# A change to a kernel

A Trainium2 kernel in raw Bass. Each change is traced through the code before it is run; then its result is given, and at the end why.

## The inputs

From the reference program:

~~~python
D_MODEL = 1024
BATCH = 1
SEQ = 256
DEPTH = 2
HEAD_DIM = 64
ROPE_THETA = 10000.0
NORM_EPS = 1e-6
NEG_INF = -1e30
D_FF = 4 * D_MODEL
Q_BLOCK = 128
MAX_POS_OFFSET = 4096
MLA_HEADS = 8
MLA_Q_RANK = 384
MLA_KV_RANK = 256
MLA_NOPE = 64
MLA_ROPE = 32
MLA_V = 64
DIL_CONFIGS = ((128, 1), (512, 4), (2048, 16))
DIL_GROUPS = len(DIL_CONFIGS)
DIL_HEADS = 4
DIFF_HEADS = 4
DIFF_DIM = 64
MOBA_HEADS = 8
MOBA_BLOCK = 256
MOBA_TOPK = 3
MOBA_Q_CHUNK = 32
N_EVEN = (DEPTH + 1) // 2
N_ODD = DEPTH // 2
EVEN_IN = MLA_Q_RANK + MLA_KV_RANK + MLA_ROPE + 3 * DIL_GROUPS * DIL_HEADS * HEAD_DIM
EVEN_OUT = MLA_HEADS * MLA_V + DIL_HEADS * HEAD_DIM
ODD_IN = 3 * DIFF_HEADS * 2 * DIFF_DIM + 3 * MOBA_HEADS * HEAD_DIM
ODD_OUT = DIFF_HEADS * 2 * DIFF_DIM + MOBA_HEADS * HEAD_DIM
GRID_W = 64
CTX_LEN = 256
N_EVEN_2 = (DEPTH + 1) // 2
N_ODD_2 = DEPTH // 2
C_HYENA = D_MODEL // 2
C_NA = D_MODEL - C_HYENA
NA_HEAD_DIM = 32
NA_HEADS = C_NA // NA_HEAD_DIM
NA_WIN_R = 8
def setup_inputs(seed=0):
    out = dict(first_inputs(seed))
    for name, value in second_inputs(seed + 1).items():
        if name != "x":
            out[name + "_2"] = value
    return out
def setup_inputs(seed=0):
    import zlib
    import numpy as np
    out = dict(_drawn_inputs(seed))
    spreads = {}
    factors = {'mla_q_lat_norm': 3.303,
     'mla_q_norm': 2.969,
     'mla_k_norm': 2.714,
     'dil_q_norm': 4.504,
     'dil_k_norm': 3.349,
     'diff_k_norm': 4.126,
     'moba_q_norm': 3.867,
     'moba_k_norm': 4.651,
     'hy_short_b_2': 2.991,
     'hy_f_freq_2': 4.273,
     'na_rpb_2': 8.479,
     'final_g_2': 8.3,
     'b_router_2': 2.951}
    for name, (base, spread) in spreads.items():
        noise = np.random.default_rng([zlib.crc32(name.encode()), seed]).standard_normal(out[name].shape)
        drawn = base * np.exp(spread * noise) if base else spread * noise
        out[name] = __import__('jax').numpy.asarray(drawn.astype(out[name].dtype))
    for name, factor in factors.items():
        out[name] = (out[name] * factor).astype(out[name].dtype)
    return out
~~~

## The kernel

This version passes the check below. Parts that the changes do not touch are left out, as marked.

~~~python
from collections import Counter
from contextlib import ExitStack, nullcontext
from dataclasses import dataclass
import numpy as np
import concourse.bass as bass
from concourse import mybir
F32 = mybir.dt.float32
F32R = mybir.dt.float32r
BF16 = mybir.dt.bfloat16
I32 = mybir.dt.int32
ALU = mybir.AluOpType
ACT = mybir.ActivationFunctionType
# ... lines 13 to 37 left out
def pack_tables_2():
# ... lines 39 to 60 left out
    fk = []
    for time in (tt, (512 - tt) % 512):
# ... lines 63 to 65 left out
        fk.append(np.concatenate([re, im0, re2], 1))
    out["k_fk"] = np.concatenate(fk, 0).astype(f)
# ... lines 68 to 78 left out
TILES = {"ada": 48, "win0": 6, "uq": 2, "ukv": 2, "out0": 2, "mlp0": 16, "mlp1": 16, "win1": 6, "out2": 2, "win2": 6,
         "out4": 2, "ffn": 17, "out6": 2, "moe": 168, "fk": 1, "fu": 1, "gm": 1, "bias": 2, "cs": 1}
def cut(name, t):
    if name in ("ada", "win0", "win1", "win2"):
        n = t % 12 if name == "ada" else t
# ... lines 84 to 92 left out
    if name == "ffn":
# ... lines 94 to 97 left out
    return {"fk": (0, 4, 0, 640), "fu": (0, 2, 0, 512), "gm": (0, 4, 0, 256), "bias": (0, 2, 2048 * t, 2048),
            "cs": (0, 2, 0, 768)}[name]
def weight(v, name, t):
    if name == "ada":
# ... lines 102 to 107 left out
    if name == "ffn":
# ... lines 109 to 113 left out
    named = {"win0": "even_w_in", "win1": "odd_w_in", "win2": "w_in_2", "out0": "even_w_out", "out2": "odd_w_out",
# ... lines 115 to 117 left out
    return v[{"fk": "k_fk", "fu": "k_fu", "gm": "k_g", "bias": "na_bias", "cs": "k_cs"}[name]]
# ... lines 119 to 155 left out
class Engine:
    def __init__(self, e, own):
        self.e, self.own, self.n, self.c, self.seen = e, own, 0, Counter(), {}
    def wait_ge(self, sem, value):
        if self.seen.get(sem.name, 0) < value:
            self.seen[sem.name] = value
            self.e.wait_ge(sem, value)
# ... lines 163 to 173 left out
class Signals:
# ... lines 175 to 179 left out
    def __getitem__(self, name):
        name = SHARED.get(name, name)
# ... lines 182 to 184 left out
    def sig(self, name, *key, by=1):
        home = SHARED.get(name, name)
# ... lines 187 to 190 left out
    def at(self, name, *key):
        return self[name], self.counted[name, key] if self.counted else 1
# ... lines 193 to 197 left out
class Plan:
# ... lines 199 to 201 left out
        self.sig, self.at, self.land, self.total = self.s.sig, self.s.at, self.s.land, self.s.total
# ... lines 203 to 299 left out
    def tables(self):
        self.accs = {}
        self.ada_of = []
        self.col_at, self.row_at = {}, {}
        cols = rows = 0
        for q in range(48):
            layer, j = q // 12, q % 12
            self.accs[q] = []
            for i in range(2 if layer == 2 and j < 4 else 1):
                self.accs[q].append(len(self.ada_of))
                self.ada_of.append((q, i))
                if j // 2 in (2, 5):
                    rows += 1
                    self.row_at[layer, j] = rows
                else:
                    cols += 1
                    self.col_at[layer, j, i] = cols
        loads = [("ada", q) for q in range(4)]
        for j in range(6):
# ... lines 319 to 331 stand in the diff
        self.load_at = {what: i for i, what in enumerate(loads)}
    def among(self, name, tiles, every, adas):
        adas, out = list(adas), []
        for i, t in enumerate(tiles):
# ... lines 336 to 341 stand in the diff
        return self.ring[i][:, 0:nk * nn].rearrange("p (k n) -> p k n", k=nk)
    def loaded(self, what):
        i = self.load_at[what]
        return self.s[f"ring{i % NSLOT}"], 16 * (i // NSLOT + 1)
    def stages(self):
        sc, xn, XN, HT = self.sc, self.xn, self.XN, self.HT
        self.U = U = v3(sc[:, 0:6144], 2)
        self.KV = KV = v3(sc[:, 6144:8192], 2)
        self.Q = v3(sc[:, 8192:9728], 2)
        self.QT = QT = v3(sc[:, 9728:11776], 8)
        self.KT = KT = v3(sc[:, 11776:13824], 8)
        self.QT2 = QT2 = v3(sc[:, 13824:15360], 6)
        self.KT2 = KT2 = v3(sc[:, 15360:16896], 6)
        self.TMP0 = [sc[:, 16896 + 384 * i:17280 + 384 * i] for i in range(4)]
        self.SQT0 = [sc[:, 18432 + 768 * i:19200 + 768 * i] for i in range(2)]
        self.KF = U[:, :, 672:1440]
        self.SQM = [U[:, i, 0:384] for i in range(2)]
        self.dil = dil = Heads("dil", [U[:, i, 1440:2208] for i in range(2)], [xn[:, 0:1536], sc[:, 18432:19968]],
                               [(0, 1), (2, 3)], [(4, 5)], 1)
        every = self.MASKB.rearrange("p (g s n) -> p g s n", g=3, s=2)[:, :, 1, :]
        for h in range(4):
            pt = v3(dil.PT[h % 2], 6)
            for b in range(2):
# ... lines 365 to 370 left out
                for g in range(3):
                    i = 4 * g + h
                    r0 = 64 * (i % 2)
                    scores.append((QT2[r0:r0 + 64, i // 2, 128 * b:128 * b + 128], KT2[r0:r0 + 64, i // 2, 0:w], w * g, w,
# ... lines 375 to 402 left out
        for h in range(4):
            pt = v3(odd.PT[h % 2], 2)
            for b in range(2):
                w = 128 * (b + 1)
                for m in range(2):
# ... lines 408 to 411 left out
                    odd.job(h, scores, w, [128 * k for k in range(b + 1)] if m else [],
                            pt[:, 0:b + 1, 128 * b:128 * b + 128], kind="second" if m else "first")
            odd.heads.append(Head(h, [U[:, kb, 1024 + 128 * h:1152 + 128 * h] for kb in range(2)], pt, 6 + h % 2,
# ... lines 415 to 510 left out
class Heads:
# ... lines 512 to 515 left out
    def job(self, h, scores, cols, blocks, view, kind="plain"):
        self.jobs.append(Job(h, scores, cols, blocks, view, kind, len(self.turned)))
        if blocks:
            self.turned.append(len(self.jobs) - 1)
            self.of[h] = self.of.get(h, []) + [len(self.jobs) - 1]
# ... lines 521 to 527 left out
    def rows(self, h, per, dv, v, pt, banks, dst, both):
        self.heads.append(Head(len(self.heads), v, pt, banks[(h // per) % len(banks)], self.groups, h % per == 0,
# ... lines 530 to 538 left out
def pool_seed(p, upto):
    while p.pool.c["tile"] < upto:
        q = p.pool.c["tile"]
        p.pool.c["tile"] += 1
        layer, j = q // 12, q % 12
        bias = p.a["ada_b" if layer < 2 else "b_ada_2"][layer % 2:layer % 2 + 1, 512 * j:512 * j + 512]
        for n in p.accs[q]:
            if n >= 4:
                p.pool.wait_ge(*p.at("summed", n - 4))
            p.pool.link(p.pool.e.memset(p.ACC[n % 4], 0.0))
            p.pool.e.dma_start(p.ACC[n % 4][0:1, :], bias).then_inc(*p.land(f"bias{n % 4}"))
def dve_products(p, count, upto):
    e = p.dve.e
    while count and p.dve.c["tile"] < upto:
        q, at = p.dve.c["tile"], p.dve.c["product"]
        accs = p.accs[q]
        k, i = at // len(accs), at % len(accs)
        n = accs[i]
        if at == 0:
            p.dve.wait_ge(*p.loaded(("ada", q)))
            p.dve.wait_ge(*p.at("silu"))
        if k == 0:
            p.dve.wait_ge(p.s[f"bias{n % 4}"], 16 * (n // 4 + 1))
        col = (p.C1 if q < 24 else p.C2) if i == 0 else p.CC
        t = p.tile(("ada", q), 8, 512)
        ins = e.scalar_tensor_tensor(out=p.ACC[n % 4], in0=t[:, k, :], scalar=col[:, k:k + 1], in1=p.ACC[n % 4],
                                     op0=ALU.mult, op1=ALU.add)
        if k == 7:
            ins.then_inc(*p.sig("acc", n))
        elif len(accs) == 1:
            p.dve.link(ins)
        elif i == 1:
            p.dve.link(ins)
        p.dve.c["product"] += 1
        if p.dve.c["product"] == 8 * len(accs):
            p.dve.c["tile"] += 1
            p.dve.c["product"] = 0
        count -= 1
def moved(p, n):
    q, i = p.ada_of[n]
    return ("gate", n) if q % 12 // 2 in (2, 5) else ("col", n)
def pe_sums(p, upto):
    e = p.pe.e
    while p.pe.c["tile"] < upto:
        q = p.pe.c["tile"]
        p.pe.c["tile"] += 1
        for i, n in enumerate(p.accs[q]):
            p.pe.wait_ge(*p.at("acc", n))
            p.pe.wait_ge(*p.at("ones"))
            if n and i == 0:
                p.pe.wait_ge(*p.at(*moved(p, n - 1)))
            b = p.ACC[n % 4]
            if moved(p, n)[0] == "gate":
                e.matmul(p.bank[7], p.ONES, b, start=True, stop=True).then_inc(*p.sig("summed", n))
                continue
            for c in range(4):
                ins = e.matmul(p.bank[7][:, 504 + 4 * i + c:505 + 4 * i + c], b[:, 128 * c:128 * c + 128], p.ONES[:, 0:1],
                               start=True, stop=True)
            ins.then_inc(*p.sig("summed", n))
def dve_columns(p, upto):
    e = p.dve.e
    while p.dve.c["moved"] < upto:
        q = p.dve.c["moved"]
        p.dve.c["moved"] += 1
        layer, j = q // 12, q % 12
        which, half = j // 2, j % 2
        for i, n in enumerate(p.accs[q]):
            if moved(p, n)[0] == "gate":
                continue
            k = {0: 0, 1: 1, 3: 2, 4: 3}[which]
            dst = p.CTXC[k] if i else p.MODC[layer][k]
            out = dst[:, 4 * half:4 * half + 4]
            sums = p.bank[7][:, 504 + 4 * i:508 + 4 * i]
            p.dve.wait_ge(*p.at("summed", p.accs[q][-1]))
            if k % 2:
                w = p.NW[2 * layer + k // 2]
                p.dve.wait_ge(*p.at("vecs"))
                e.scalar_tensor_tensor(out=out, in0=sums, scalar=1.0, in1=w[:, 4 * half:4 * half + 4],
                                       op0=ALU.add, op1=ALU.mult).then_inc(*p.sig("col", n))
            else:
                e.tensor_copy(out, sums).then_inc(*p.sig("col", n))
def act_gates(p, upto):
    while p.act.c["moved"] < upto:
        q = p.act.c["moved"]
        p.act.c["moved"] += 1
        layer, j = q // 12, q % 12
        n = p.accs[q][0]
        if moved(p, n)[0] != "gate":
            continue
        s = 2 * layer + (j // 2 == 5)
        p.act.wait_ge(*p.at("summed", n))
        if s >= 4:
            p.act.wait_ge(*p.at("gated", s - 4, 3))
        p.act.e.copy(p.GROW[s % 4][:, 512 * (j % 2):512 * (j % 2) + 512], p.bank[7]).then_inc(*p.sig("gate", n))
def mod_at(p, layer, which, i=0):
    return moved(p, p.accs[12 * layer + 2 * which + 1][i])
# ... lines 635 to 788 left out
def out_at(p, s, i):
    streams = {1: ("mlp0", 63), 3: ("mlp1", 63), 5: ("ffn", 65)}
# ... lines 791 to 932 left out
def act_exp(p, A, i):
# ... lines 934 to 937 left out
    if k >= 0:
        if A.jobs[k].kind == "first":
# ... lines 940 to 1000 left out
def act_begin(p):
# ... lines 1002 to 1032 left out
    act_gates(p, 4)
def pool_begin(p):
    p.pool.e.memset(p.ROWS, 0.0).then_inc(*p.sig("rows"))
    p.pool.e.memset(p.ONES, 1.0).then_inc(*p.sig("ones"))
    pool_seed(p, 4)
def pe_begin(p):
    p.pe.wait_ge(*p.total("cond"))
    p.pe.e.transpose(p.bank[0][:, 0:24], p.ROWS[0:24, :], p.IDENT[0:24, 0:24]).then_inc(*p.sig("condT"))
    pe_sums(p, 1)
    p.pe.wait_ge(*p.at("posf"))
    p.pe.e.transpose(p.bank[1][:, 0:128], p.ROWS, p.IDENT).then_inc(*p.sig("vecT"))
    pe_sums(p, 4)
def dve_begin(p):
# ... lines 1046 to 1048 left out
    dve_products(p, 16, 4)
    dve_columns(p, 1)
    dve_products(p, 8, 4)
# ... lines 1052 to 1055 left out
    dve_columns(p, 2)
    dve_products(p, 8, 4)
    dve_columns(p, 4)
# ... lines 1059 to 1111 left out
def pe_even(p):
    U, HT = p.U, p.HT
    pe_modulated(p, 0)
    for j in range(6):
        pe_project(p, "u0", "win0", j, U0[j], 8, lambda k, b: HT[:, k, 128 * b:128 * b + 128], lambda k: ht_at(p, 0, k))
        if j:
            pe_sums(p, 4 + j)
    pe_sums(p, 10)
# ... lines 1120 to 1142 left out
    p.pe.wait_ge(*p.at(*moved(p, p.accs[9][0])))
# ... lines 1144 to 1161 left out
    for t in range(2):
        pe_out(p, 0, 6, lambda k, b: HT[:, k, 128 * b:128 * b + 128], ready, t)
        pe_sums(p, 11 + t)
    pe_sums(p, 13)
# ... lines 1166 to 1190 left out
def dve_even(p):
# ... lines 1192 to 1194 left out
    for j in range(6):
# ... lines 1196 to 1200 left out
        dve_products(p, 8, 5 + j)
        if j:
            dve_columns(p, 4 + j)
    dve_columns(p, 10)
# ... lines 1205 to 1218 left out
    for i, one, two, end in steps(p.dil):
        dve_round(p, p.dil, one, two, end)
        if i:
            dve_products(p, 1, 13)
# ... lines 1223 to 1235 left out
    for _, one, two, end in steps(p.mla):
        dve_round(p, p.mla, one, two, end)
        dve_products(p, 1, 13)
    dve_gated(p, 0)
    dve_columns(p, 13)
# ... lines 1241 to 1247 left out
def act_even(p):
# ... lines 1249 to 1252 left out
    for j in range(6):
# ... lines 1254 to 1267 left out
        if j:
            act_gates(p, 4 + j)
    act_gates(p, 10)
# ... lines 1271 to 1309 left out
    act_gates(p, 12)
def pool_even(p):
    e, U = p.pool.e, p.U
    pool_seed(p, 13)
# ... lines 1314 to 1317 left out
                   p.RQ[:, 24 + col + h0:30 + col + h0], name, 1, 64, p.TMP0[2], p.TMP0[3])
    for i, one, two, end in steps(p.dil):
        if one is not None:
            pool_scale(p, p.dil, one)
        for m in range(3 * i, 3 * i + 3):
            if m == 1:
                p.pool.wait_ge(*p.at("putA", "ukv", 3))
                p.pool.wait_ge(*p.at("tp", "dk", 2))
                e.tensor_copy(v3(p.KF[:, 1, :], 8)[:, :, 0:64], v3(p.KV[:, 1, :], 8)[:, :, 0:64])
                e.tensor_copy(v3(p.KF[:, 1, :], 8)[:, :, 64:96], bc(U[:, 1, 640:672], 1, [128, 8, 32])).then_inc(
                    *p.sig("keysG"))
            elif 11 <= m < 19 and (m - 11) % 2 == 1:
                p.pool.wait_ge(*p.at("rstd", "m"))
                mla_rotate(p, p.pool, "G", (m - 11) // 2, 1)
    for _, one, two, end in steps(p.mla):
        if one is not None:
            pool_scale(p, p.mla, one)
    pool_seed(p, 14)
    pool_added(p, 0)
# ... lines 1337 to 1342 stand in the diff
    pe_modulated(p, s)
    for n in range(64):
        if n < 32:
            hi, lo = st.parts(p, n)
            hi, lo = p.r(hi), p.r(lo)
            out = p.bank[4 + n % 3][:, 0:256]
            p.pe.wait_ge(*p.at("lowp", st.tag, n))
            if n >= 3:
                p.pe.wait_ge(*p.at("relu", st.tag, n - 3))
            for k in range(8):
                p.pe.wait_ge(*ht_at(p, s, k))
                ins = three(p, out, (hi[:, k, :], lo[:, k, :]), (p.r(HT[:, k, :]), p.r(HTL[:, k, :])), k == 0, k == 7)
            ins.then_inc(*p.sig("piece", st.tag, n))
        else:
# ... lines 1357 to 1364 stand in the diff
    act_squares(p, s)
    act_norm(p, s)
    act_high(p, st, 0)
    act_modulated(p, s)
    p.act.wait_ge(*p.at("tp", f"n{s}", 3))
    act_high(p, st, 1)
    act_high(p, st, 2)
    for n in range(64):
        act_high(p, st, n + 3)
        if n < 32:
            q, out = p.TBM[n % 4], p.bank[4 + n % 3][:, 0:256]
            p.act.wait_ge(*p.at("piece", st.tag, n))
            if n >= 4:
                p.act.wait_ge(*p.at("hidden", st.tag, n - 4))
# ... lines 1379 to 1386 stand in the diff
    dve_low(p, st, 0)
    dve_modulated(p, s)
    dve_low(p, st, 1)
# ... lines 1390 to 1399 stand in the diff
    s, tag = 1 + 2 * l, f"mlp{l}"
    for n in range(64):
        if n < 32:
            q = p.TBM[n % 4]
            p.pool.wait_ge(*p.at("square", tag, n))
# ... lines 1405 to 1416 stand in the diff
    p.pe.e.matmul(p.bank[7][0:64, 128:384], p.FW[0:33, 0:64], p.FW[0:33, 128:384], start=True, stop=True).then_inc(
        *p.sig("filter", 0))
    pe_modulated(p, 2)
    def turn_heads(i, banks):
        for ev in rotated(p, f"h{i}"):
            p.pe.wait_ge(*ev)
        base = p.BASES[i][0]
        pe_turn(p, f"h{i}", lambda b, c: U[:, b, base + 128 * c:base + 128 * c + 128], 4, banks)
    for j in range(6):
        pe_project(p, "u1", "win1", j, 512, 8, lambda k, b: HT[:, k, 128 * b:128 * b + 128], lambda k: ht_at(p, 2, k))
        if j == 2:
            turn_heads(0, [0, 1])
        if j == 3:
            p.pe.wait_ge(*turn_at(p, "h0", 0))
            p.pe.wait_ge(*turn_at(p, "h0", 1))
            turn_heads(1, [0, 1])
        if j == 0:
            p.pe.wait_ge(*p.at("sine", "f0"))
            p.pe.e.matmul(p.bank[7][0:64, 128:384], p.FW[:, 64:128], p.H1, start=True, stop=True).then_inc(
                *p.sig("filter", 1))
        if j == 5:
# ... lines 1438 to 1445 stand in the diff
    p.pe.wait_ge(*turn_at(p, "h2", 1))
    for i, one, two, end in steps(p.odd):
        if i == 8:
            p.pe.wait_ge(*turn_at(p, "h3", 1))
        if i == 33:
# ... lines 1451 to 1457 stand in the diff
            p.pe.wait_ge(*p.at("onorm"))
            pe_turn(p, "ot", lambda b, c: p.XN[:, b, 128 * c:128 * c + 128], 4, [7])
    ready = lambda k: turn_at(p, "ot", k // 2) if k < 4 else o_at(p, p.odd, k)
# ... lines 1461 to 1467 stand in the diff
    base, name = p.BASES[i]
    c0, c1 = odd_stats(i)
    for b in range(2):
        p.dve.wait_ge(*p.at("hsq", i, b))
        p.dve.e.tensor_reduce(p.SQ[:, c0 + 8 * b:c0 + 8 * b + 8], v3(p.SQT2[b], 8), X_AXIS, ALU.add).then_inc(
            *p.sig("hss", i, b))
    p.dve.wait_ge(*p.at("hss", i, 1))
    dve_rstd(p, f"h{i}", p.SQ[:, c0:c1], p.RQ[:, c0:c1], 64)
    rotate(p, p.dve, "D", f"h{i}", v3(p.U[:, 0, base:base + 512], 8), p.RQ[:, c0:c0 + 8], name, 0, 64,
           p.TMP2[0], p.TMP2[1])
def act_heads(p, i):
    base = p.BASES[i][0]
    u = base // 256
    p.act.wait_ge(*projected(p, "u1", u))
    p.act.wait_ge(*projected(p, "u1", u + 1))
    for b in range(2):
        if i:
            p.act.wait_ge(*p.at("hss", i - 1, b))
        p.act.e.activation(v3(p.SQT2[b], 8), v3(p.U[:, b, base:base + 512], 8), ACT.Square).then_inc(*p.sig("hsq", i, b))
# ... lines 1487 to 1495 left out
    p.dve.wait_ge(*p.at("filter", i))
    p.dve.e.tensor_scalar(p.TA, p.bank[7][0:64, 128:384], p.FB[i][0:64, 0:1], p.FFREQ[0:64, i:i + 1],
                          ALU.add, ALU.mult).then_inc(*p.sig("filtered", i))
    p.dve.wait_ge(*p.at("filtered", i))
    dve_sine(p, f"f{i}", p.TA, p.TN, p.H1, 0)
def dve_odd(p):
    e, U = p.dve.e, p.U
    dve_norm(p, 2)
    dve_modulated(p, 2)
    p.dve.wait_ge(*p.at("shortT"))
    e.tensor_copy(p.VC2, p.bank[7][:, 0:64]).then_inc(*p.sig("shorts"))
    dve_filter(p, 0)
    dve_rope_table(p, "diff_q_norm", 0.125)
    dve_rope_table(p, "diff_k_norm")
    dve_rope_table(p, "moba_q_norm", 0.125)
    dve_rope_table(p, "moba_k_norm")
    for j in range(6):
        dve_put(p, "u1", 2 * j, U[:, 0, 512 * j:512 * j + 512], 512)
# ... lines 1514 to 1520 stand in the diff
            dve_turn(p, "h0", p.AT[0], 4, [0, 1])
            dve_heads(p, 1)
        if j == 3:
            dve_turn(p, "h1", p.AT[1], 4, [0, 1])
        if j == 4:
            dve_heads(p, 2)
# ... lines 1527 to 1534 stand in the diff
    e.tensor_reduce(LAM[:, 0:1], LV[:, 0:64], X_AXIS, ALU.add)
    p.dve.link(e.tensor_tensor(LV[:, 128:192], LV[:, 128:192], LV[:, 192:256], ALU.mult))
    e.tensor_reduce(LAM[:, 1:2], LV[:, 128:192], X_AXIS, ALU.add).then_inc(*p.sig("lamsum"))
    p.dve.wait_ge(*p.at("lamexp"))
    p.dve.link(e.tensor_tensor(LAM[:, 2:3], LAM[:, 1:2], LAM[:, 0:1], ALU.subtract))
    p.dve.link(e.tensor_scalar(LAM[:, 2:3], LAM[:, 2:3], -LAM_INIT, None, ALU.add))
    for i in range(4):
        ins = e.tensor_scalar(p.SUBF[:, i:i + 1], p.SUBLN, 1.0 - LAM_INIT, None, ALU.mult)
# ... lines 1543 to 1549 stand in the diff
            for b in range(2):
                p.dve.wait_ge(*p.at("osq", b))
                e.tensor_reduce(p.SQ[:, 64 + 4 * b:68 + 4 * b], v3(p.SQT2[b], 4), X_AXIS, ALU.add).then_inc(
                    *p.sig("oss", b))
            p.dve.wait_ge(*p.at("oss", 1))
# ... lines 1555 to 1563 stand in the diff
    e.dma_start(p.LV, a["diff_lambda"][0].rearrange("a b -> (a b)").partition_broadcast(128)).then_inc(*p.land("lambda"))
    e.dma_start(p.FW[0:33, 0:64], a["hy_f_w1_2"][0]).then_inc(*p.land("filters_in"))
    e.dma_start(p.FW[:, 64:128], a["hy_f_w2_2"][0]).then_inc(*p.land("filters_in"))
    e.dma_start(p.FW[0:33, 128:384], a["k_feats"]).then_inc(*p.land("filters_in"))
    p.act.wait_ge(*p.at("rows2"))
    e.dma_start(p.ROWS2[0:36, :], a["hy_short_w_2"][0].rearrange("s (k p) -> (s k) p", p=128)).then_inc(
        *p.land("shorts_in"))
    e.dma_start(p.ROWS2[36:48, :], fold(a["hy_short_b_2"][0])).then_inc(*p.land("shorts_in"))
    act_norm(p, 2)
    act_modulated(p, 2)
    act_sine(p, "f0", p.H1, p.H1)
    for j in range(6):
# ... lines 1576 to 1581 stand in the diff
            act_turn(p, "h0", p.AT[0], 4, [0, 1])
            act_heads(p, 1)
        if j == 3:
            act_turn(p, "h1", p.AT[1], 4, [0, 1])
        if j == 4:
            act_heads(p, 2)
        if j == 5:
            act_turn(p, "h2", p.AT[2], 4, [0, 1])
# ... lines 1590 to 1596 stand in the diff
            act_turn(p, "h3", p.AT[3], 4, [7])
        if i == 19:
            for g in (2, 3):
                p.act.wait_ge(*o_at(p, p.odd, g))
            for b in range(2):
                e.activation(v3(p.SQT2[b], 4), v3(p.XN[:, b, 0:512], 4), ACT.Square).then_inc(*p.sig("osq", b))
            act_root(p, "o", p.SQ[:, 64:72])
        if i == 27:
            p.act.wait_ge(*p.at("subln"))
            act_turn(p, "ot", p.HT, 4, [7], p.SUBF)
def pool_odd(p):
    e = p.pool.e
    p.pool.wait_ge(*out_at(p, 1, 3))
    e.memset(p.ROWS2, 0.0).then_inc(*p.sig("rows2"))
# ... lines 1611 to 1617 stand in the diff
        if i == 19:
            p.pool.wait_ge(*p.at("rstd", "o"))
            for b in range(2):
# ... lines 1621 to 1629 stand in the diff
    p.pe.wait_ge(*p.total("w3_in"))
    p.pe.wait_ge(*p.at("gated", 3, 3))
    for u in range(8):
        b, o, s_ = u // 4, u // 2 % 2, u % 2
        if u >= 5:
            p.pe.wait_ge(*p.at("windowed", u - 5))
        e.matmul(p.bank[2 + u % 5], p.H1[:, 128 * b:128 * b + 128], p.W3[:, 512 * (2 * o + s_):512 * (2 * o + s_) + 512],
                 start=True, stop=True).then_inc(*p.sig("taps", u))
    for o in range(2):
        p.pe.wait_ge(*p.at("windowed", 7))
        for b in range(2):
            p.pe.wait_ge(*p.at("absolute", o, b))
            for s_ in range(2):
                ins = e.matmul(p.bank[5 + o], p.ONES, p.AB[:, 1024 * b + 512 * s_:1024 * b + 512 * s_ + 512],
                               start=(b == 0 and s_ == 0), stop=(b == 1 and s_ == 1))
        ins.then_inc(*p.sig("abssum", o))
    p.pe.wait_ge(*p.loaded(("fk", 0)))
    fk = p.tile(("fk", 0), 4, 640)
    for u in range(10):
# ... lines 1649 to 1653 left out
        for b in range(2):
            for s_ in range(2):
                ins = e.matmul(p.bank[2 + u % 5], fk[:, 2 * s_ + b, 128 * m:128 * m + 128], p.HR[:, b, o, s_, :],
# ... lines 1657 to 1711 left out
def pe_in2(p):
    e, HT = p.pe.e, p.HT
    for j in range(6):
        t = p.tile(("win2", j), 8, 512)
        p.pe.wait_ge(*p.loaded(("win2", j)))
        for u in range(IN2_U[j], IN2_U[j + 1]):
            ps = p.bank[2 + u % 5]
            if u >= 5:
                p.pe.wait_ge(*in2_at(p, u - 5))
            i = u - IN2_U[j]
            for c in range(2 if j < 3 else 1):
                for k in range(8):
                    if j < 3:
                        p.pe.wait_ge(*ht_at(p, 4, k))
                        ins = e.matmul(ps[:, 256 * c:256 * c + 256], t[:, k, 256 * i + 128 * c:256 * i + 128 * c + 128],
                                       HT[:, k, :], start=(k == 0), stop=(k == 7))
                    else:
                        if i >= 2:
                            p.pe.wait_ge(*turn_at(p, "ctx", k // 2))
                        src = HT if i < 2 else p.HTC
                        ins = e.matmul(ps, src[:, k, 128 * (i % 2):128 * (i % 2) + 128], t[:, k, :],
# ... lines 1733 to 1739 stand in the diff
        if "DA"[u % 2] == side:
            dst, double = banks[u]
            ps = v3(p.bank[2 + u % 5], 2) if double else p.bank[2 + u % 5]
            E.wait_ge(*p.at("in2", u))
            ins = E.e.tensor_copy(dst, ps) if side == "D" else E.e.copy(dst, ps)
            ins.then_inc(*p.sig("in2" + side, u))
def hz_at(p, u):
    return p.at("hzA" if u % 2 else "hzD", u)
def put_hz(p, E, side):
    for u in range(6):
        if "DA"[u % 2] == side:
            b, c4 = u // 3, u % 3
            dst = p.HZ[:, b, 512 * c4:512 * c4 + 512]
            E.wait_ge(*p.at("hzT", u))
            ins = E.e.tensor_copy(dst, p.bank[2 + u % 5]) if side == "D" else E.e.copy(dst, p.bank[2 + u % 5])
            ins.then_inc(*p.sig("hz" + side, u))
def pe_mix(p):
    e, UQ, KVC = p.pe.e, p.UQ, p.KVC
    pe_spectrum(p)
    pe_modulated(p, 4)
    p.pe.wait_ge(*p.at("ctxn"))
    p.pe.wait_ge(*turn_at(p, "n4", 2))
    p.pe.wait_ge(*turn_at(p, "n4", 3))
# ... lines 1763 to 1768 stand in the diff
        ps = p.bank[2 + u % 5]
        if u < 5:
            p.pe.wait_ge(*in2_at(p, 15 - (15 - u) % 5))
        else:
            p.pe.wait_ge(*hz_at(p, u - 5))
        for i in range(4):
            ins = e.transpose(ps[:, 128 * i:128 * i + 128], p.ZC[:, 4 * c4 + i, 128 * b:128 * b + 128], p.IDENT)
        ins.then_inc(*p.sig("hzT", u))
    p.pe.wait_ge(*turn_at(p, "ctx", 2))
    p.pe.wait_ge(*turn_at(p, "ctx", 3))
    pe_turn(p, "ka", lambda b, c: UQ[:, b, 512 + 128 * c:640 + 128 * c], 4, [0, 1])
    p.pe.wait_ge(*turn_at(p, "ka", 0))
    p.pe.wait_ge(*turn_at(p, "ka", 1))
    pe_turn(p, "kc", lambda b, c: KVC[:, b, 128 * c:128 * c + 128], 4, [0, 1])
    p.pe.wait_ge(*turn_at(p, "kc", 0))
    p.pe.wait_ge(*turn_at(p, "kc", 1))
    p.pe.wait_ge(*p.at("qscaled"))
    pe_turn(p, "qa", lambda b, c: UQ[:, b, 128 * c:128 * c + 128], 4, [0, 1])
    p.pe.wait_ge(*turn_at(p, "qa", 0))
# ... lines 1788 to 1794 stand in the diff
            pe_conv(p, i // 4)
    p.pe.wait_ge(*p.at("convolved", 1, 1))
    pe_turn(p, "hy", lambda b, c: p.HZ[:, b, 512 + 128 * c:640 + 128 * c], 4, [0, 1])
# ... lines 1798 to 1804 stand in the diff
    if step < 2:
        c = step
        fu = p.tile(("fu", 0), 2, 512)
        p.pe.wait_ge(*p.loaded(("fu", 0)))
        if o:
            p.pe.wait_ge(*p.at("convolved", 0, 1))
        if step:
            p.pe.wait_ge(*p.at("spectra", o, 0))
        for f, bank in ((c, 6), (2 + c, 7)):
            for b in range(2):
                ins = e.matmul(p.bank[bank], fu[:, b, 128 * f:128 * f + 128], p.HZ[:, b, 0:512],
                               start=(b == 0), stop=(b == 1))
        ins.then_inc(*p.sig("freq", o, c))
    else:
        b = step - 2
        gm = p.tile(("gm", 0), 4, 256)
        p.pe.wait_ge(*p.loaded(("gm", 0)))
        p.pe.wait_ge(*p.at("product", o, 1))
        for f in range(4):
# ... lines 1824 to 1858 left out
        c = step
        p.pool.wait_ge(*p.at("real", o, c))
        e.tensor_tensor(p.YF[c], p.YF[c], p.TM[:, 0, :], ALU.subtract)
        p.pool.wait_ge(*p.at("spectra", o, c))
        e.tensor_tensor(p.YF[2 + c], p.YF[2 + c], p.TM[:, 1, :], ALU.add).then_inc(*p.sig("product", o, c))
def act_mix(p):
    a, e = p.a, p.act.e
    p.act.wait_ge(*out_at(p, 3, 3))
    e.dma_start(p.CX, a["ctx_2"][0].rearrange("(b p) d -> p b d", p=128)).then_inc(*p.land("ctx_in"))
    e.dma_start(p.W3, a["hy_f_w3_2"][0]).then_inc(*p.land("w3_in"))
    act_squares(p, 4)
    e.dma_start(p.WIN, a["k_win"].rearrange("(b p) c -> p b c", p=128)).then_inc(*p.land("win_in"))
    act_norm(p, 4)
    act_spectrum(p)
    act_modulated(p, 4)
    p.act.wait_ge(*p.at("spectrum", 9))
    p.act.wait_ge(*p.at(*mod_at(p, 2, 0, 1)))
    p.act.wait_ge(*p.at(*mod_at(p, 2, 1, 1)))
    act_turn(p, "ctx", p.HTC, 8, [0, 1], p.CTXC[1], p.CTXC[0])
# ... lines 1878 to 1884 stand in the diff
            p.act.wait_ge(*p.at("shorts"))
# ... lines 1886 to 1891 stand in the diff
    act_turn(p, "qa", p.QA, 4, [0, 1])
    p.act.wait_ge(*p.at("tp", "kc", 1))
    for o in range(2):
        e.dma_start(p.SKIP[o], a["hy_skip_2"][0, o].partition_broadcast(128)).then_inc(*p.land("skip_in"))
# ... lines 1896 to 1902 stand in the diff
    dve_spectrum(p)
    dve_modulated(p, 4)
    dve_turn(p, "ctx", p.HTC, 8, [0, 1], p.CTXC[1], p.CTXC[0])
    e.memset(p.ZT[:, :, 0:1], 0.0)
# ... lines 1907 to 1915 stand in the diff
            for c in range(12):
                p.dve.wait_ge(*p.at("left", c))
                p.dve.link(e.scalar_tensor_tensor(out=p.ZC[:, c, :], in0=p.ZT[:, c, 1:257], scalar=p.SW[1][:, c:c + 1],
                                                  in1=p.ZC[:, c, :], op0=ALU.mult, op1=ALU.add))
                e.scalar_tensor_tensor(out=p.ZC[:, c, :], in0=p.ZT[:, c, 2:258], scalar=p.SW[2][:, c:c + 1],
                                       in1=p.ZC[:, c, :], op0=ALU.mult, op1=ALU.add).then_inc(*p.sig("short", c))
    put_hz(p, p.dve, "D")
    p.dve.wait_ge(*in2_at(p, 7))
    for b in range(2):
        ins = e.tensor_scalar(p.UQ[:, b, 0:512], p.UQ[:, b, 0:512], 32 ** -0.5, None, ALU.mult)
    ins.then_inc(*p.sig("qscaled"))
    dve_turn(p, "ka", p.KA, 4, [0, 1])
    dve_turn(p, "kc", p.KC, 4, [0, 1])
    dve_turn(p, "qa", p.QA, 4, [0, 1])
    for i, one, two, end in steps(p.na):
        dve_round(p, p.na, one, two, end)
        if i % 4 == 3 and i < 32:
# ... lines 1933 to 1948 stand in the diff
                  p.HBF, lambda t: (8, 512) if t < 11 else (min(4, 22 - 4 * (t - 11)), 1024))
def ffn_part(n):
    return n % 4 // 2, 2 * (n // 4) + n % 2
# ... lines 1952 to 1958 stand in the diff
    pe_modulated(p, 5)
    for n in range(66):
        if n < 44:
            hi, lo = st.parts(p, n)
            hi, lo = p.r(hi), p.r(lo)
            p.pe.wait_ge(*p.at("lowp", "ffn", n))
            if n >= 5:
                p.pe.wait_ge(*ffn_free(p, n - 5))
            for k in range(8):
                p.pe.wait_ge(*ht_at(p, 5, k))
                ins = three(p, p.bank[2 + n % 5][:, 0:256], (hi[:, k, :], lo[:, k, :]),
                            (p.r(HT[:, k, :]), p.r(HTL[:, k, :])), k == 0, k == 7)
            ins.then_inc(*p.sig("piece", "ffn", n))
        else:
            k = n - 44
            if k == 0:
                for q in range(39, 44):
                    p.pe.wait_ge(*ffn_free(p, q))
            p.pe.wait_ge(*p.at("hidden", "ffn", k))
            pe_down(p, st, n, 5, lambda k, b: tuple(p.r(p.HF[i][:, k, 128 * b:128 * b + 128]) for i in range(2)), k, 22)
        pe_sums(p, FFN_SUMS.get(n, 0))
def act_ffn(p):
# ... lines 1981 to 1988 left out
    for n in range(66):
        act_high(p, st, n + 5)
        if n < 44:
            m, j = ffn_part(n)
            if m == 0:
                p.act.wait_ge(*p.at("piece", "ffn", n))
# ... lines 1995 to 1997 left out
        act_gates(p, FFN_SUMS.get(n - 2, 0))
def dve_ffn(p):
# ... lines 2000 to 2005 left out
    for n in range(66):
        dve_low(p, st, n + 5)
        if n < 44:
            m, j = ffn_part(n)
            if m:
                p.dve.wait_ge(*p.at("silued", j))
                p.dve.wait_ge(*p.at("piece", "ffn", n))
                if j >= 4:
                    p.dve.wait_ge(*p.at("hidden", "ffn", j - 4))
                p.dve.e.tensor_tensor(p.FBF[j % 4], p.TBF[j % 4], p.bank[2 + n % 5][:, 0:256], ALU.mult).then_inc(
                    *p.sig("prod", j))
        if n >= 2:
            dve_products(p, 1 if n < 44 else 2, 48)
        dve_columns(p, FFN_SUMS.get(n - 2, 0))
    dve_gated(p, 5)
def pool_ffn(p):
    e = p.pool.e
    for j in range(22):
        f, hi, lo = p.FBF[j % 4], p.HF[0][:, j, :], p.HF[1][:, j, :]
# ... lines 2025 to 2032 stand in the diff
def pe_fourier(p):
    e = p.pe.e
    cs = p.tile(("cs", 0), 2, 768)
    pe_modulated(p, 6)
    p.pe.wait_ge(*p.loaded(("cs", 0)))
    for u in range(12):
        ps = p.bank[2 + u % 5]
        if u >= 5:
            p.pe.wait_ge(*fourier_at(p, u - 5))
        if u < 8:
            g, b = u // 2, u % 2
            for k in range(2):
                p.pe.wait_ge(*ht_at(p, 6, 2 * g + k))
                ins = e.matmul(ps, p.HT[:, 2 * g + k, 128 * b:128 * b + 128], cs[:, k, 0:512], start=(k == 0), stop=(k == 1))
        else:
            g = u - 8
            for b in range(2):
                p.pe.wait_ge(*fourier_at(p, 2 * g + b))
# ... lines 2051 to 2072 left out
    cut = []
# ... lines 2074 to 2350 left out
def sp_loads(p, whats):
    for what in whats:
        i = p.load_at[what]
        if i >= NSLOT:
            p.sp.wait_ge(*freed(p, p.loads[i - NSLOT]))
# ... lines 2356 to 2360 left out
def freed(p, what):
    name, t = what
    at = p.at
    if name == "ada":
        return at("acc", p.accs[t][-1])
    if name in ("win0", "win1", "uq", "ukv"):
        return at("proj", {"win0": "u0", "win1": "u1"}.get(name, name), 2 * t + 1)
    if name == "win2":
# ... lines 2369 to 2373 left out
    if name == "ffn":
# ... lines 2375 to 2379 left out
    return {"fk": at("fkdone", 9), "fu": at("freq", 1, 1), "gm": at("time", 1, 1), "cs": at("four", 11)}[name]
def sp_program(p):
# ... lines 2382 to 2385 left out
    sp_loads(p, [what for what in p.loads if what[0] != "moeb"])
# ... lines 2387 to 2454 left out
def more_sp(p):
    sp_loads(p, [what for what in p.loads if what[0] == "moeb"])
# ... lines 2457 to 2546 left out
~~~

## The check

Each version is built for the chip and then run in the instruction-level simulator with its race detector on. The run must end, and the outputs must be finite and agree with the reference within bounds. A version can fail by a data race, a semaphore race, a deadlock, NaN or inf, wrong values, a read of memory that it has not written, or a refusal by the build. The simulator fills memory that was never written with NaN and refuses most reads of bytes that still belong to an earlier tile. The race detector takes semaphore waits and drains, with what follows from them, as order. Queue order serves between TensorE's matmuls and transposes, except in the row-tile case below; on another engine it does not order a compute instruction's write after an earlier compute instruction's read, whatever the distance. It also counts as data races, when nothing orders them, two engines on one PSUM bank and 32-partition quadrant, reads included; two matmuls from different row tiles of one tiling mode into one bank and quadrant; and two Pool instructions in which different Q7 cores both read or both write the same 16 partitions, the cores being counted from each operand's start partition. A wait on an engine's compute instruction covers its earlier compute instructions. Most reads of SBUF or PSUM bytes last written under another tensor's name are refused, padding included.

## Change 1, to the kernel above

~~~diff
--- before.py
+++ after.py
@@ -319,13 +319,12 @@
             loads += [("win0", j), ("ada", 4 + j)]
         loads += [("uq", 0), ("uq", 1), ("ukv", 0), ("ukv", 1), ("ada", 10), ("ada", 11), ("out0", 0), ("ada", 12),
                   ("out0", 1)]
-        loads += self.among("mlp0", range(16), 2, range(13, 20))
-        loads += self.among("win1", range(6), 1, range(20, 24)) + [("ada", 24), ("out2", 0), ("ada", 25), ("out2", 1)]
-        loads += self.among("mlp1", range(16), 2, range(26, 33))
-        loads += [("fk", 0)] + self.among("win2", range(6), 1, range(33, 39))
+        loads += self.among_mlp("mlp0", 13)
+        loads += self.among("win1", range(6), 1, range(22, 25)) + [("ada", 25), ("out2", 0), ("ada", 26), ("out2", 1)]
+        loads += self.among_mlp("mlp1", 27)
+        loads += [("fk", 0)] + self.among("win2", range(6), 1, range(36, 42))
         loads += [("fu", 0), ("gm", 0), ("bias", 0), ("bias", 1), ("out4", 0), ("out4", 1)]
-        loads += self.among("ffn", range(10), 2, range(39, 44)) + [("ffn", 10)]
-        loads += self.among("ffn", range(11, 17), 1, range(44, 48))
+        loads += self.among("ffn", range(17), 2, range(42, 48))
         loads += [("cs", 0), ("out6", 0), ("out6", 1)]
         loads += [(tag, t) for tag in ("moe", "moeb") for t in range(8 * 21)]
         self.loads = loads
@@ -336,6 +335,14 @@
             out.append((name, t))
             if i % every == every - 1 and adas:
                 out.append(("ada", adas.pop(0)))
+        return out
+    def among_mlp(self, name, first):
+        out = self.among(name, range(8), 2, range(first, first + 4))
+        for t in range(8, 16):
+            out.append((name, t))
+            if t in (9, 10, 11, 13, 14):
+                first += 1
+                out.append(("ada", first + 3))
         return out
     def tile(self, what, nk, nn):
         i = self.load_at[what] % NSLOT
@@ -1337,6 +1344,8 @@
 def mlp_stream(p, l):
     return Stream(f"mlp{l}", pieces(range(8), False, lambda t: 8, 512, 1024) + pieces(range(8, 16), True, lambda t: 4, 1024, 1024),
                   p.HBM, lambda t: (8, 512) if t < 8 else (4, 1024))
+MLP_ADA = (13, 27)
+MLP_SUMS = {13: 1, 21: 2, 29: 3, 37: 4, 42: 5, 47: 6, 53: 7, 58: 8, 62: 9}
 def pe_mlp(p, l):
     s, st = 1 + 2 * l, mlp_stream(p, l)
     HT, HTL = p.HT, p.HTLM
@@ -1357,8 +1366,7 @@
             k = n - 32
             p.pe.wait_ge(*p.at("hidden", st.tag, k))
             pe_down(p, st, n, s, lambda k, b: tuple(p.r(p.HID[i][:, k, 128 * b:128 * b + 128]) for i in range(2)), k, 32)
-        if n % 8 == 5 and n >= 13:
-            pe_sums(p, 13 * l + 13 + n // 8)
+        pe_sums(p, MLP_ADA[l] + MLP_SUMS.get(n, 0))
 def act_mlp(p, l):
     e = p.act.e
     s, st = 1 + 2 * l, mlp_stream(p, l)
@@ -1379,8 +1387,8 @@
             e.activation(q, out, ACT.Relu).then_inc(*p.sig("relu", st.tag, n))
             p.act.wait_ge(*p.at("relu", st.tag, n))
             e.activation(p.r(p.HID[0][:, n, :]), q, ACT.Square).then_inc(*p.sig("square", st.tag, n))
-        if n % 8 == 7 and n >= 15:
-            act_gates(p, 13 * l + 13 + n // 8)
+        act_gates(p, MLP_ADA[l] + MLP_SUMS.get(n - 2, 0))
+    act_gates(p, MLP_ADA[l] + 9)
 def dve_mlp(p, l):
     s, st = 1 + 2 * l, mlp_stream(p, l)
     dve_norm(p, s)
@@ -1390,10 +1398,10 @@
     dve_low(p, st, 2)
     for n in range(64):
         dve_low(p, st, n + 3)
-        if 2 <= n < 58:
-            dve_products(p, 2 if l and n < 18 else 1, 20 + 13 * l)
-        if n % 8 == 7 and n >= 15:
-            dve_columns(p, 13 * l + 13 + n // 8)
+        if n >= 2:
+            dve_products(p, 2 if (l and n < 10) or (n >= 32 and n % 2) else 1, MLP_ADA[l] + 9)
+        dve_columns(p, MLP_ADA[l] + MLP_SUMS.get(n - 2, 0))
+    dve_columns(p, MLP_ADA[l] + 9)
     dve_gated(p, s)
 def pool_mlp(p, l):
     e = p.pool.e
@@ -1405,12 +1413,13 @@
             p.pool.link(e.tensor_tensor(q, q, q, ALU.mult))
             e.tensor_tensor(p.r(p.HID[1][:, n, :]), q, p.r(p.HID[0][:, n, :]), ALU.subtract).then_inc(
                 *p.sig("hidden", tag, n))
-        if n % 8 == 4 + 2 * l and n < 62:
-            pool_seed(p, 13 * l + 15 + n // 8)
+        if n % 8 == 4 + 2 * l and n < 32:
+            pool_seed(p, MLP_ADA[l] + 2 + n // 8)
+    pool_seed(p, MLP_ADA[l] + 9)
     pool_added(p, s)
 def pe_odd(p):
     U, HT = p.U, p.HT
-    p.pe.wait_ge(*p.at(*moved(p, p.accs[19][0])))
+    p.pe.wait_ge(*p.at(*moved(p, p.accs[21][0])))
     p.pe.wait_ge(*p.total("shorts_in"))
     p.pe.e.transpose(p.bank[7][:, 0:128], p.ROWS2, p.IDENT).then_inc(*p.sig("shortT"))
     p.pe.wait_ge(*p.total("filters_in"))
@@ -1438,8 +1447,7 @@
             p.pe.wait_ge(*turn_at(p, "h1", 0))
             p.pe.wait_ge(*turn_at(p, "h1", 1))
             turn_heads(2, [0, 1])
-        if j >= 2:
-            pe_sums(p, 19 + j)
+        pe_sums(p, (0, 0, 23, 24, 0, 25)[j])
     p.pe.wait_ge(*projected(p, "u1", 10))
     p.pe.wait_ge(*projected(p, "u1", 11))
     p.pe.wait_ge(*turn_at(p, "h2", 0))
@@ -1451,7 +1459,7 @@
             p.pe.wait_ge(*turn_at(p, "ot", 1))
         pe_round(p, p.odd, one, two, end)
         if i == 3:
-            p.pe.wait_ge(*p.at(*moved(p, p.accs[23][0])))
+            p.pe.wait_ge(*p.at(*moved(p, p.accs[24][1])))
             turn_heads(3, [7])
         if i == 27:
             p.pe.wait_ge(*o_at(p, p.odd, 5))
@@ -1461,7 +1469,7 @@
     for t in range(2):
         pe_out(p, 2, 8, lambda k, b: HT[:, k, 128 * b:128 * b + 128], ready, t)
         p.pe.wait_ge(*o_at(p, p.odd, 7))
-        pe_sums(p, 25 + t)
+        pe_sums(p, 26 + t)
 def odd_stats(i):
     return 16 * i, 16 * i + 16
 def dve_heads(p, i):
@@ -1514,7 +1522,7 @@
         if j == 0:
             dve_filter(p, 1)
         else:
-            dve_products(p, 8, min(20 + j, 24))
+            dve_products(p, 8, 25)
         if j == 1:
             dve_heads(p, 0)
         if j == 2:
@@ -1527,8 +1535,7 @@
         if j == 5:
             dve_turn(p, "h2", p.AT[2], 4, [0, 1])
             dve_heads(p, 3)
-        if j >= 2:
-            dve_columns(p, 19 + j)
+        dve_columns(p, (0, 0, 23, 24, 0, 25)[j])
     LV, LAM = p.LV, p.LAM
     p.dve.wait_ge(*p.total("lambda"))
     p.dve.link(e.tensor_tensor(LV[:, 0:64], LV[:, 0:64], LV[:, 64:128], ALU.mult))
@@ -1543,7 +1550,7 @@
     ins.then_inc(*p.sig("subln"))
     for i, one, two, end in steps(p.odd):
         dve_round(p, p.odd, one, two, end)
-        dve_products(p, 1, 26)
+        dve_products(p, 1, 27)
         if i == 3:
             dve_turn(p, "h3", p.AT[3], 4, [7])
         if i == 19:
@@ -1555,9 +1562,9 @@
             dve_rstd(p, "o", p.SQ[:, 64:72], p.RQ[:, 64:72], 128)
         if i == 27:
             dve_turn(p, "ot", p.HT, 4, [7], p.SUBF)
-    dve_columns(p, 25)
+    dve_columns(p, 26)
     dve_gated(p, 2)
-    dve_columns(p, 26)
+    dve_columns(p, 27)
 def act_odd(p):
     a, e, U = p.a, p.act.e, p.U
     act_squares(p, 2)
@@ -1576,6 +1583,7 @@
         act_put(p, "u1", 2 * j + 1, U[:, 1, 512 * j:512 * j + 512], 512)
         if j == 0:
             act_sine(p, "f1", p.H1, p.H1)
+        act_gates(p, (0, 0, 23, 24, 0, 25)[j])
         if j == 1:
             act_heads(p, 0)
         if j == 2:
@@ -1590,7 +1598,6 @@
             act_heads(p, 3)
     p.act.wait_ge(*p.at("lamsum"))
     e.activation(p.LAM[:, 0:2], p.LAM[:, 0:2], ACT.Exp).then_inc(*p.sig("lamexp"))
-    act_gates(p, 24)
     for i, one, two, end in steps(p.odd):
         act_round(p, p.odd, one, two, end)
         if i == 3:
@@ -1611,7 +1618,7 @@
     for j in range(6):
         if j in (1, 2, 4, 5):
             pool_heads(p, (0, 0, 1, 0, 2, 3)[j])
-        pool_seed(p, (22, 23, 24, 24, 25, 26)[j])
+        pool_seed(p, (25, 25, 25, 25, 26, 27)[j])
     for i, one, two, end in steps(p.odd):
         if one is not None:
             pool_scale(p, p.odd, one)
@@ -1621,9 +1628,8 @@
                 o = v3(p.XN[:, b, 0:512], 4)
                 ins = e.tensor_tensor(o, o, bc(p.RQ[:, 64 + 4 * b:68 + 4 * b], 2, [128, 4, 128]), ALU.mult)
             ins.then_inc(*p.sig("onorm"))
-    pool_seed(p, 27)
+    pool_seed(p, 28)
     pool_added(p, 2)
-    pool_seed(p, 28)
 def pe_spectrum(p):
     e = p.pe.e
     p.pe.wait_ge(*p.at("sine", "f1"))
@@ -1733,7 +1739,7 @@
                                        start=(k == 0), stop=(k == 7))
             ins.then_inc(*p.sig("in2", u))
         if j:
-            pe_sums(p, 33 + j)
+            pe_sums(p, 36 + j)
 def put_in2(p, E, side, j):
     banks = in2_banks(p)
     for u in range(IN2_U[j], IN2_U[j + 1]):
@@ -1763,6 +1769,7 @@
     pe_turn(p, "ctx", lambda b, c: p.CX[:, b, 128 * c:128 * c + 128], 8, [0, 1])
     p.pe.wait_ge(*p.at("spectrum", 9))
     pe_in2(p)
+    pe_sums(p, 42)
     p.pe.wait_ge(*p.at("short", 11))
     for u in range(6):
         b, c4 = u // 3, u % 3
@@ -1788,7 +1795,7 @@
     p.pe.wait_ge(*turn_at(p, "qa", 1))
     for u in range(1, 6):
         p.pe.wait_ge(*hz_at(p, u))
-    p.pe.wait_ge(*p.at(*moved(p, p.accs[37][0])))
+    p.pe.wait_ge(*p.at(*moved(p, p.accs[41][0])))
     for i, one, two, end in steps(p.na):
         pe_round(p, p.na, one, two, end)
         if i % 4 == 3 and i < 32:
@@ -1798,7 +1805,6 @@
     ready = lambda k: turn_at(p, "hy", k // 2) if k < 4 else o_at(p, p.na, k - 4)
     for t in range(2):
         pe_out(p, 4, 8, lambda k, b: p.HT[:, k, 128 * b:128 * b + 128], ready, t)
-    pe_sums(p, 39)
 def pe_conv(p, m):
     e = p.pe.e
     o, step = m // 4, m % 4
@@ -1878,7 +1884,7 @@
     for j in range(6):
         put_in2(p, p.act, "A", j)
         if j:
-            act_gates(p, 33 + j)
+            act_gates(p, 36 + j)
         if j == 3:
             p.act.wait_ge(*in2_at(p, 4))
             p.act.wait_ge(*in2_at(p, 5))
@@ -1886,6 +1892,7 @@
             for c in range(12):
                 e.activation(p.ZC[:, c, :], p.ZT[:, c, 0:256], ACT.Identity, bias=p.SB[:, c:c + 1],
                              scale=p.SW[0][:, c:c + 1]).then_inc(*p.sig("left", c))
+    act_gates(p, 42)
     put_hz(p, p.act, "A")
     act_turn(p, "ka", p.KA, 4, [0, 1])
     act_turn(p, "kc", p.KC, 4, [0, 1])
@@ -1896,7 +1903,6 @@
     for i, one, two, end in steps(p.na):
         act_round(p, p.na, one, two, end)
     act_turn(p, "hy", p.HT, 4, [0, 1])
-    act_gates(p, 39)
 def dve_mix(p):
     e = p.dve.e
     dve_norm(p, 4)
@@ -1907,9 +1913,9 @@
     e.memset(p.ZT[:, :, 257:258], 0.0).then_inc(*p.sig("edges"))
     for j in range(6):
         put_in2(p, p.dve, "D", j)
-        dve_products(p, 8, 34 + j)
+        dve_products(p, 8, 37 + j)
         if j:
-            dve_columns(p, 33 + j)
+            dve_columns(p, 36 + j)
         if j == 3:
             p.dve.wait_ge(*in2_at(p, 5))
             p.dve.wait_ge(*in2_at(p, 4))
@@ -1933,16 +1939,15 @@
             dve_conv(p, i // 4)
     dve_turn(p, "hy", p.HT, 4, [0, 1])
     dve_gated(p, 4)
-    dve_columns(p, 39)
 def pool_mix(p):
-    pool_seed(p, 39)
+    pool_seed(p, 42)
     for i, one, two, end in steps(p.na):
         if one is not None:
             pool_scale(p, p.na, one)
         if i % 4 == 3 and i < 32:
             pool_conv(p, i // 4)
-    pool_seed(p, 40)
     pool_added(p, 4)
+    pool_seed(p, 46)
 def ffn_stream(p):
     return Stream("ffn", pieces(range(11), False, lambda t: 8, 512, 1024)
                   + pieces(range(11, 17), True, lambda t: min(4, 22 - 4 * (t - 11)), 1024, 1024),
@@ -1952,7 +1957,7 @@
 def ffn_free(p, n):
     m, j = ffn_part(n)
     return p.at("prod", j) if m else p.at("silued", j)
-FFN_SUMS = {13: 40, 21: 41, 29: 42, 37: 43, 46: 44, 50: 45, 54: 46, 58: 47, 62: 48}
+FFN_SUMS = {13: 43, 21: 44, 29: 45, 37: 46, 46: 47, 52: 48}
 def pe_ffn(p):
     st = ffn_stream(p)
     HT, HTL = p.HT, p.HTLF
@@ -2025,8 +2030,7 @@
         p.pool.wait_ge(*p.at("prod", j))
         p.pool.link(e.tensor_copy(p.r(hi), f))
         e.tensor_tensor(p.r(lo), f, p.r(hi), ALU.subtract).then_inc(*p.sig("hidden", "ffn", j))
-        pool_seed(p, {2: 41, 6: 42, 10: 43, 14: 44, 18: 45, 20: 46, 21: 47}.get(j, 0))
-    pool_seed(p, 48)
+        pool_seed(p, {8: 47, 12: 48}.get(j, 0))
     pool_added(p, 5)
 def fourier_at(p, u):
     return p.at("fourA" if u % 2 else "fourD", u)
~~~

### Trace

1. Hunks, in order.
 - `tables`: ada tiles redistributed: mlp0 13–21, win1 22–24, then 25 and 26, mlp1 27–35, win2 36–41, ffn 42–47.
 - `among_mlp`: new interleaving in the ring.
 - `MLP_ADA`, `MLP_SUMS`: PE, ACT, DVE and Pool schedules in the MLPs (bank 7, ACC[0..3], `bias`, `acc`, `summed`, `col`, `gate`).
 - `pe_odd`, `dve_odd`, `act_odd`, `pool_odd`: tiles 22–26, seeds to 28, moved waits on bank 7.
 - `pe_in2`, `pe_mix`, `act_mix`, `dve_mix`, `pool_mix`: tiles 36–41, seeds to 46.
 - `FFN_SUMS`, `pool_ffn`: tiles 42–47.

2. Numbering. Tiles 24–27 have two accumulators: q24→24,25; q25→26,27; q26→28,29; q27→30,31. For q≥28, n=q+4, and for q<24, n=q. Gates are q=4,5,10,11 modulo 12. No buffer or shape grows.

3. Is each ada tile loaded once? `among_mlp("mlp0", 13)` gives 13–16 after t=1,3,5,7. Then t=9 raises `first` to 14 and loads 17, and t=10,11,13,14 load 18,19,20,21. For mlp1 the result is 27–35. `among("ffn", range(17), 2, range(42,48))` places six. All of 13–47 appear once.

4. Does DVE finish products before PE wants them in mlp0? One per n from n=2, then two at odd n≥32: totals reach 8 at n=9, 16 at 17, 24 at 25, 32 at 33, 40 at 38, 48 at 43, 56 at 49, 64 at 54, 72 at 59. PE sums at 13,21,29,37,42,47,53,58,62. Each comes later. For mlp1, q27 needs 16: `l and n < 10` gives 2×8 at n=2..9, so the series continues at the same n with 8 added, and 80 is reached at n=59.

5. Can Pool seeding stall? In mlp0, n=4 seeds q14 (summed 10), 12→q15, 20→q16, 28→q17 (summed 13, PE n=13). DVE begins those at 10, 18, 26 and 33. The last four, q18–21, wait for summed 14–17 after Pool's last `hidden`; PE gives these at 21,29,37,42. DVE begins q18 at n=39, q21 at n=55. No cycle. In mlp1, n=6,14,22,30 seed q28–31, waiting for summed 28–31; 30 and 31 come at PE n=13. Then q32–35 wait for 32–35, the last at PE n=42. That closes too.

6. Readers in the MLPs. DVE and ACT take q two trips after PE, the last after the loop. PE waits `moved(p, n - 1)` before each tile's first sum. For mlp1 n=62, q35 waits gate q34; ACT copies it at n=60 after PE n=58. ACT had run `act_high` 62 at n=59, so PE is not starved. DVE at n=15 waits PE n=13, whose low part was made at DVE n=10.

7. Ring. `NSLOT` is left out, so try four. In mlp0, tile 4 takes a13's slot, freed at n=9 and needed by `dve_low` 16 at n=13. Tile 10 takes a16's (n=33), needed at 37; tile 13 takes a18's (43), needed at 49; tile 14 takes a19's (49), needed at 53. In ffn, tile 4 follows a42 (n=9), needed at 11; tile 10 follows a45 (33), needed at 35; tile 12 follows a46 (41), needed at 43. In odd, win1 4 follows a23, completed in DVE j=2. No cycle is found. More slots only relax this.

8. `pe_odd`, bank 7. Start waits for col 21, which `dve_columns(22)` makes before `dve_gated(1)`. Now q22, a gate writing all 512 columns, is summed at j=2. Are the short and filter results still unread? Acc 22 comes from DVE j=1, after the VC2 copy and `dve_filter(p, 1)` at j=0. The wait on acc 22 therefore covers both reads.

9. ACT's new gate call at j=2 stands before `act_turn` h0. It waits for summed 22, which PE issues after `turn_heads(0, [0, 1])`. Does that turn need ACT's evacuation? Four chunks make two groups (`turn_at(k // 2)`), one per bank, so it does not need its own evacuation. Its rotation inputs come from `act_heads(0)`, j=1. At j=3 summed 23 follows h0's evacuation, finished in ACT j=2. DVE made acc 22 and 23 at j=1 and j=2, before its turn calls. Closed.

10. q24: DVE makes 8 products at j=3 and 8 at j=4; PE sums at j=5; `dve_columns(25)` follows. Before turn h3 into bank 7 PE waits `accs[24][1]`, n=25, the later DVE read, which covers n=24. The removed wait on gate 23 is implied, because the q24 sum waits for it.

11. Odd rounds: q25 and q26 need 32 products, and rounds run past i=33. Pool: seed 26 at j=4 waits for summed 22,23; seed 27 at j=5 waits for 24,25, with heads 3 issued before. `pool_seed(p, 28)` now precedes `pool_added(2)`: n=30,31 wait for summed 26,27, both q25, from `pe_sums(26)` at t=0, after `dve_columns(25)` and the q25 products. It does not wait for q26. The move is safe. `dve_columns(26)` before `dve_gated` needs only that same sum.

12. Mix: DVE makes q36+j at j; PE sums q35+j at j≥1, then q41 after `pe_in2`. q40 waits col 43, read by DVE at j=4; q41 waits gate 44, copied by ACT at j=5. The convolution's bank 7 use waits gate 45. `act_gates(p, 42)` precedes `put_hz`, while PE's hz transposes follow the sum. Pool's n=40..45 wait for summed 36..41, the last from PE j=2. DVE's skipped count for q41 is a gate, passed over in ffn.

13. GROW: q28,29 use s=4 (wait gated 0), q34,35 s=5, q40,41 s=6 (gated 2, done), q46,47 s=7 (gated 3). Modulation columns and gates all come earlier than their consumers: q27 in mlp1 before mix, q30–33 before ffn, q36–39 before fourier, q22,23 before mlp1's gating.

14. ffn: products finish at n=9,17,25,33,41,46; PE sums at 13,21,29,37,46,52. `pool_seed(p, 46)` waits for summed 42–45, done in mix. j=8 (n=18) seeds q46, waiting for summed 46 from PE n=13; j=12 (n=26) seeds q47, waiting for 47 from n=21. DVE begins them at 34 and 42.

15. Weighing: every tile is loaded, seeded, multiplied, summed and moved once and in order. The riskiest new access is the whole-bank gate sum of q22 over the filter region of bank 7, closed by `p.pe.wait_ge(*p.at("acc", n))`. The left-out ring size and helpers leave a small doubt about a stall. The forecast is a pass.

Verdict before the run: it passes the check (chance of passing: 88 in 100).

### Result

The version passed the check. It also gave the right result on a Trainium2 chip.

## Why change 1 passed

A near version deadlocked:

~~~text
DeadlockException: Deadlock detected!
simulate(): machine quiescent with 22 timeline(s) still parked — deadlock:
  core 0 I-12572: parked on SemWait { wait: SyncWait { sync_type: semaphore, id: 116, ant_name: Some("s_proj"), wait_mode: sem_ge_imm, wait_value: Some(30), wait_reg: None }, receive_overhead_ns: 8 }
  core 0 I-15889: parked on SemWait { wait: SyncWait { sync_type: semaphore, id: 116, ant_name: Some("s_proj"), wait_mode: sem_ge_imm, wait_value: Some(29), wait_reg: None }, receive_overhead_ns: 7 }
[cut]
~~~

From that version to this one:

~~~diff
--- before.py
+++ after.py
@@ -1584,4 +1584,5 @@
         if j == 0:
             act_sine(p, "f1", p.H1, p.H1)
+        act_gates(p, (0, 0, 23, 24, 0, 25)[j])
         if j == 1:
             act_heads(p, 0)
@@ -1598,5 +1599,4 @@
     p.act.wait_ge(*p.at("lamsum"))
     e.activation(p.LAM[:, 0:2], p.LAM[:, 0:2], ACT.Exp).then_inc(*p.sig("lamexp"))
-    act_gates(p, 25)
     for i, one, two, end in steps(p.odd):
         act_round(p, p.odd, one, two, end)
~~~

The tight spot is `pe_odd`. Its sums now run at `(0, 0, 23, 24, 0, 25)[j]`, so q22 is summed into bank 7 at j=2 and q23 at j=3. Both are gates. Before q23, `pe_sums` waits for `moved(p, n - 1)`, gate 22, which only ACT's `act_gates` signals.

The near version called `act_gates(p, 25)` only after ACT's whole projection loop. To leave that loop ACT needs projections 9 and 11 from PE. PE would stop at j=3 waiting for gate 22 and never project j=4, so ACT could not move on. The message fits: `s_proj` waits for 29 and 30. With 12 u0, 4 uq and 4 ukv projections counted first, these are u1 projections 8 and 9, likely DVE's and ACT's puts at j=4.

The passing line `act_gates(p, (0, 0, 23, 24, 0, 25)[j])` copies gate 22 at j=2 and gate 23 at j=3, before ACT's next put. Sum 22 follows `turn_heads(0, [0, 1])`, and ACT's heads 0 were done at j=1, so the new wait closes no cycle. The rule comes from the code: a tile's first bank-7 sum waits for the previous sum's reader.

The trace in hindsight. The forecast was right. Steps 9 and 10 decided it: the gate call at j=2 can be met, and the q24 sum waits for gate 23. Neither states that sum 23's wait for gate 22 forces the ACT call inside the loop; step 15 instead ranks the filter region of bank 7 as the riskiest access. Step 7 rests on a guess, `NSLOT` being four, and its claim that more slots only relax the ring was not worked out. Step 9 relies on the left-out body of `pe_turn`. The pass settles that the printed schedule neither stalls nor races in the simulator, and the separate chip run gave the right result; neither shows the value of `NSLOT`.

To carry over. When sums sharing one PSUM bank are moved earlier in a projection loop, check that each one's reader is called on its own engine before that engine next waits for a projection which the summing engine issues after the following sum.
